# A change to a kernel

A Trainium2 kernel in raw Bass. Each change is traced through the code before it is run; then its result is given, and at the end why.

## The inputs

From the reference program:

~~~python
D_MODEL = 1024
BATCH = 1
SEQ = 512
DEPTH = 1
CHUNK = 64
MIX_WIDTH = D_MODEL
GM_WIDTH = MIX_WIDTH // 2
GM_BLOCK = 128
GM_GROUPS = 4
GM_CH = GM_WIDTH // GM_GROUPS
MLA_HEADS = 8
QK_NOPE = 64
QK_ROPE = 32
QK_DIM = QK_NOPE + QK_ROPE
V_DIM = 64
MLA_WIDTH = MLA_HEADS * V_DIM
Q_LORA = 384
KV_LORA = 256
ROPE_THETA = 10000.0
Q_BLOCK = 128
IN_COLS = 2 * GM_WIDTH + Q_LORA + KV_LORA + QK_ROPE
N_EXPERTS = 64
TOP_K = 8
N_GROUPS = 8
TOPK_GROUPS = 4
EXPERT_FF = 256
SHARED_FF = 256
ROUTED_SCALE = 2.5
EXPERT_BLOCK = 8
EPS = 1e-6
kernel_name = "hybrid_gmlp_mla_moe_adaln_trunk"
_drawn_inputs = setup_inputs
def setup_inputs(seed: int = 0) -> dict:
    key = jax.random.key(seed)
    ks = jax.random.split(key, 32)
    L, D = DEPTH, D_MODEL
    def nrm(k, shape, scale):
        return jax.random.normal(k, shape, dtype=jnp.float32) * scale
    def gain(k, shape):
        return 1.0 + 0.02 * jax.random.normal(k, shape, dtype=jnp.float32)
    offset = jax.random.randint(ks[2], (BATCH, 1), 0, 256, dtype=jnp.int32) * CHUNK
    positions = offset + jnp.arange(SEQ, dtype=jnp.int32)[None, :]
    return {
        "x": nrm(ks[0], (BATCH, SEQ, D), 1.0),
        "c": nrm(ks[1], (BATCH, D), 1.0),
        "positions": positions,
        "norm_mix_g": gain(ks[3], (L, D)),
        "norm_ffn_g": gain(ks[4], (L, D)),
        "w_ada": nrm(ks[5], (L, D, 6 * D), 0.5 * D ** -0.5),
        "b_ada": nrm(ks[6], (L, 6 * D), 0.02),
        "w_in": nrm(ks[7], (L, D, IN_COLS), D ** -0.5),
        "gm_ln_g": gain(ks[8], (L, GM_GROUPS, GM_CH)),
        "gm_ln_b": nrm(ks[9], (L, GM_GROUPS, GM_CH), 0.02),
        "gm_ws": nrm(ks[10], (L, GM_GROUPS, GM_BLOCK, GM_BLOCK), GM_BLOCK ** -0.5),
        "gm_bs": gain(ks[11], (L, GM_GROUPS, GM_BLOCK)),
        "q_a_g": gain(ks[12], (L, Q_LORA)),
        "w_q_up": nrm(ks[13], (L, Q_LORA, MLA_HEADS * QK_DIM), Q_LORA ** -0.5),
        "kv_a_g": gain(ks[14], (L, KV_LORA)),
        "w_kv_up": nrm(ks[15], (L, KV_LORA, MLA_HEADS * (QK_NOPE + V_DIM)), KV_LORA ** -0.5),
        "q_norm_g": gain(ks[16], (L, QK_DIM)),
        "k_norm_g": gain(ks[17], (L, QK_DIM)),
        "out_norm_g": gain(ks[18], (L, MIX_WIDTH)),
        "w_out": nrm(ks[19], (L, MIX_WIDTH, D), MIX_WIDTH ** -0.5),
        "w_router": nrm(ks[20], (L, D, N_EXPERTS), D ** -0.5),
        "router_bias": nrm(ks[21], (L, N_EXPERTS), 0.01),
        "w_exp_gate": nrm(ks[22], (L, N_EXPERTS, D, EXPERT_FF), D ** -0.5),
        "w_exp_up": nrm(ks[23], (L, N_EXPERTS, D, EXPERT_FF), D ** -0.5),
        "w_exp_down": nrm(ks[24], (L, N_EXPERTS, EXPERT_FF, D), EXPERT_FF ** -0.5),
        "w_sh_gate": nrm(ks[25], (L, D, SHARED_FF), D ** -0.5),
        "w_sh_up": nrm(ks[26], (L, D, SHARED_FF), D ** -0.5),
        "w_sh_down": nrm(ks[27], (L, SHARED_FF, D), SHARED_FF ** -0.5),
    }
def setup_inputs(seed=0):
    import zlib
    import numpy as np
    out = dict(_drawn_inputs(seed))
    spreads = {}
    factors = {'norm_mix_g': 4.232,
     'gm_ln_g': 27.906,
     'gm_ln_b': 32.392,
     'gm_bs': 23.117,
     'q_a_g': 8.0,
     'kv_a_g': 4.703,
     'q_norm_g': 5.923,
     'k_norm_g': 8.0,
     'out_norm_g': 3.948,
     'norm_ffn_g': 2.926}
    for name, (base, spread) in spreads.items():
        noise = np.random.default_rng([zlib.crc32(name.encode()), seed]).standard_normal(out[name].shape)
        drawn = base * np.exp(spread * noise) if base else spread * noise
        out[name] = __import__('jax').numpy.asarray(drawn.astype(out[name].dtype))
    for name, factor in factors.items():
        out[name] = (out[name] * factor).astype(out[name].dtype)
    return out
~~~

## The kernel

This version passes the check below. Parts that the changes do not touch are left out, as marked.

~~~python
from contextlib import ExitStack
import numpy as np
import concourse.bass as bass
from concourse import mybir
F32 = mybir.dt.float32
F32R = mybir.dt.float32r
I32 = mybir.dt.int32
ALU = mybir.AluOpType
ACT = mybir.ActivationFunctionType
AX = mybir.AxisListType
P = 128
KB = 1024
# ... lines 13 to 25 left out
def trunk_kernel(nc, a, out):
    S, D = a["x"].shape[1:]
    T = S // P
    C = D // P
# ... lines 30 to 42 left out
    NE, _, FF = a["w_exp_gate"].shape[1:]
    FC = FF // P
    EG = NE // N_GROUPS
    BANK = 512
    ADA = a["w_ada"].shape[2] // BANK
    ADA_FIRST = 4
    HK = C // 2
    MAXX = 32
# ... lines 51 to 54 left out
    out_rows = out.rearrange("b s d -> (b s) d")
    with ExitStack() as ctx:
# ... lines 57 to 59 left out
        def at(name, kb, shape, dt=F32):
            return nc.alloc_sbuf_tensor_at(name, shape, dt, offset=base + int(kb * KB))
        def sem(name):
            return ctx.enter_context(nc.semaphore(name))
        bank = [ctx.enter_context(nc.psum_tensor(f"bank{i}", [P, BANK], F32)) for i in range(8)]
# ... lines 65 to 70 left out
        ada_w = [at(f"ada_w{i}", kb, [P, C, BANK]) for i, kb in enumerate((94, 110, 40))]
        h = at("h_sb", 126, [P, T, D])
        hT = at("hT", 143, [P, C, S])
        first_w = [at(f"first_w{i}", kb, [P, HK, D]) for i, kb in enumerate((94, 110, 167, 40))]
        acc_sh1 = at("acc_sh1", 159, [P, D])
        acc_g1 = at("acc_g1", 28, [P, D])
        bias0 = [at(f"bias0_{i}", kb, [P, BANK]) for i, kb in enumerate((19.5, 21.5, 16))]
# ... lines 78 to 96 left out
        w_kv_high = [at(f"w_kv_high{i}", kb, [P, H * KVD], F32R) for i, kb in enumerate((163, 89))]
        w_kv_low = at("w_kv_low", 135, [P, KC, H * KVD], F32R)
        latT_high = at("latT_high", 56, [P, QC + KC, S], F32R)
        latT_low = [at(f"latT_low{i}", kb, [P, S], F32R) for i, kb in enumerate((66, 68, 70, 21, 93))]
# ... lines 101 to 107 left out
        w_out = [at(f"w_out{i}", kb, [P, C // 2, D]) for i, kb in enumerate((40, 143))]
        w_out_high = [at(f"w_out_high{i}", kb, [P, C // 4, D], F32R) for i, kb in enumerate((96, 104, 112, 16))]
        w_out_low = [at(f"w_out_low{i}", kb, [P, C // 2, D], F32R) for i, kb in enumerate((40, 143))]
        mixT_high = [at(f"mixT_high{i}", kb, [P, C, 2 * P], F32R) for i, kb in enumerate((159, 80))]
        mixT_low = [at(f"mixT_low{i}", kb, [P, C, 2 * P], F32R) for i, kb in enumerate((167, 88))]
# ... lines 113 to 121 left out
        shared = at("shared_rows", 32, [P, D])
        sco = at("sco", 151, [P, T, NE])
        bia = at("bia", 152, [P, T, NE])
        rep = at("rep", 153, [P, T, NE])
        m8 = at("m8", 154, [P, T * N_GROUPS, 8])
        cge = at("cge", 32, [P, T, N_GROUPS, N_GROUPS])
        cgt = at("cgt", 33, [P, T, N_GROUPS, N_GROUPS])
        comb = at("comb", 34, [P, T, NE])
        gsum = at("gsum", 150.25, [P, T, N_GROUPS])
        gmask = at("gmask", 150.375, [P, T, N_GROUPS])
        gneg = at("gneg", 150.5, [P, T, N_GROUPS])
        grank = at("grank", 150.625, [P, T, N_GROUPS])
        v8 = at("v8", 150.75, [P, T, 8])
        wsum = at("wsum", 150.9375, [P, T])
# ... lines 136 to 144 stand in the diff
        D_AT = (72, 80, 175.5, 120)
        w_gu = [[at(f"w_gu{half}_{i}", kb, [P, 2, HC, FF]) for i, kb in enumerate(GU_AT[half])] for half in range(2)]
        w_d = [at(f"w_d{i}", kb, [P, FC, D]) for i, kb in enumerate(D_AT)]
        gu_low = [[at(f"gu_low{half}_{i}", kb, [P, 2, HC, FF], F32R) for i, kb in enumerate(GU_AT[half])] for half in range(2)]
        d_low = [at(f"d_low{i}", kb, [P, FC, D], F32R) for i, kb in enumerate(D_AT)]
        gu_high = [at(f"gu_high{half}", kb, [P, 2, HC, FF], F32R) for half, kb in enumerate((16, 88))]
        d_high = at("d_high", 112, [P, FC, D], F32R)
        oute = [at(f"oute{i}", 159 + 4 * i, [P, D]) for i in range(2)]
        pay = at("pay", 96, [P, T, NE, 2])
        selm = at("selm", 100, [P, T, NE])
        posm = at("posm", 101, [P, T, NE])
        onehot = at("onehot", 134, [P, T, P])
# ... lines 157 to 161 left out
        xe = [at(f"xe{i}", kb, [P, D + NE]) for i, kb in enumerate((141.75, 146, 167, 171.25))]
# ... lines 163 to 190 left out
        cact = small("cact", [P, C])
        acc = [small(f"ada_acc{i}", [P, BANK]) for i in range(3)]
# ... lines 193 to 223 left out
        list_i = small("list_i", [P, 2 * MAXX], I32)
        list_f = small("list_f", [P, 2 * MAXX])
        row_tab = small("row_tab", [P, T], I32)
# ... lines 227 to 230 left out
        b_col = [small("b_sh1_col", [P, C]), small("b_g1_col", [P, C])]
        sh1_col = small("sh1_col", [P, C])
        g1_col = small("g1_col", [P, C])
        ld = {n: sem("ld_" + n) for n in ("x", "c", "pos", "gmix", "gffn", "small", "ws", "wlat", "wv", "wu", "wq", "wr", "wsh", "wsd")}
        ld_ada = [sem(f"ld_ada{i}") for i in range(3)]
        ld_first = [ld_ada[0], ld_ada[1], sem("ld_first2"), ld_ada[2], sem("ld_first3")]
        ld_wout = [sem("ld_wout0"), sem("ld_wout1")]
        (consts, dve_step, pool_step, silu_c, col_ok, col_mm, ada_dve, acc_ok, ada_mm, mod_ok, g1_ok,
         g2_ok, ss_ok, std_ok, h_ok, hT_tr, hT_raw, hT_ok, wsT_tr, wsT_ok, proj_mm, proj_ok) = (sem(n) for n in (
            "consts", "dve_step", "pool_step", "silu_c", "col_ok", "col_mm", "ada_dve", "acc_ok", "ada_mm",
# ... lines 241 to 253 left out
        (sgu_mm, ssilu_ok, shw_ok, shT_tr, shT_ok, sd_mm, sh_ok) = (sem(n) for n in (
            "sgu_mm", "ssilu_ok", "shw_ok", "shT_tr", "shT_ok", "sd_mm", "sh_ok"))
        wsd_ok = sem("wsd_ok")
        st_sh = sem("st_sh")
# ... lines 258 to 270 left out
        def num(E, d=0):
# ... lines 272 to 280 left out
        def first(E):
            return E[0] is None and E[1] == 0
        def unrolled(E, r):
            return E[0] is None and E[1] == r
        def wait(eng, s, value):
            if not isinstance(value, int) or value > 0:
                eng.wait_ge(s, value)
        apart_sem = {"sp": sem("sp_apart"), "pool": sem("pool_apart")}
# ... lines 289 to 299 left out
        def extra_blocks(eng, step):
            eng.wait_ge(list_ok, 2)
            n = eng.value_load(nextra[0:1, 0:1], min_val=0, max_val=MAXX)
            with eng.If(n > 0):
                with eng.Fori(0, n) as i:
                    step(i)
            return n
        def ada_buffer(j):
            n = j - ADA_FIRST
            return n % 3, 32 * (n // 3 + 1) + 16
        QK_EARLY = 8
        def head_bank(f):
            return (PT_BANK, PT_BANK + 1, SIDE)[f % 3] if f < QK_EARLY else SIDE
        def heads_of(i):
# ... lines 314 to 319 stand in the diff
            n, r = divmod(i - MIX_AT, 2)
            return n if r == 0 and 0 <= n < T else None
        def mixT_part(m, n):
            t, half = divmod(n, 2)
            return m[t // 2][:, half * 4:half * 4 + 4, t % 2 * P:(t % 2 + 1) * P]
# ... lines 325 to 330 stand in the diff
        w_ada_v = a["w_ada"][0].rearrange("(p c) n -> p c n", c=C)
        def bcast(ap, n):
            return ap.rearrange("l n -> (l n)").unsqueeze(0).to_broadcast([P, n])
        lat_cuts = [(n0, min(n0 + BANK, LAT)) for n0 in range(0, LAT, BANK)]
        NL = len(lat_cuts)
        V0 = T * NL
        U0 = V0 + T
        NI = T * H
        EXTRA0 = NE // 4
        HW = HC // 2
        SPLIT = (HC, HC - 1)
        ups = [(w_q_high[:], w_q_low[:], w_q[:])] + [(w_kv_high[c][:], w_kv_low[:, c], w_kv[:, c]) for c in range(KC)]
        block = ctx.enter_context(nc.Block())
        @block.sync
        def _(sp):
            sp.dma_start(cT[:], a["c"].rearrange("b (p c) -> p (b c)", c=C)).then_inc(ld["c"], 16)
            w_in_v = a["w_in"][0].rearrange("(p c) n -> p c n", c=C)
            for n in range(ADA_FIRST):
                s, k0 = divmod(n, 2)
                src = w_ada_v[:, k0 * HK:(k0 + 1) * HK, s * D:(s + 1) * D]
                if n < ADA_FIRST - 1:
                    sp.dma_start(first_w[n][:], src).then_inc(ld_first[n], 16)
                else:
                    for c in range(0, HK, 2):
                        sp.dma_start(first_w[n][:, c:c + 2], src[:, c:c + 2]).then_inc(ld_first[n + c // 2], 16)
                if n == 0:
                    sp.dma_start(x[:], x_dram).then_inc(ld["x"], 16)
            sp.dma_start(w_lat[:], w_in_v[:, :, 2 * GW:]).then_inc(ld["wlat"], 16)
            sp.wait_ge(bias_zero, 1)
# ... lines 360 to 365 stand in the diff
                    sp.dma_start(w_v[:], w_in_v[:, :, GW:2 * GW]).then_inc(ld["wv"], 16)
                if j == ADA_FIRST + 4:
                    sp.wait_ge(hT_tr, 2 * T)
                    sp.dma_start(w_q[:], a["w_q_up"][0].rearrange("(p c) n -> p c n", c=QC)).then_inc(ld["wq"], 16)
                    sp.dma_start(w_kv[:], a["w_kv_up"][0].rearrange("(p c) n -> p c n", c=KC)).then_inc(ld["wq"], 16)
            sp.wait_ge(ada_dve, ADA)
            sp.dma_start(w_u[:], w_in_v[:, :, 0:GW]).then_inc(ld["wu"], 16)
            w_out_v = a["w_out"][0].rearrange("(p c) n -> p c n", c=C)
            sp.wait_ge(qk_ok, T)
            sp.dma_start(gffn[:], bcast(a["norm_ffn_g"], D)).then_inc(ld["gffn"], 16)
            sp.wait_ge(proj_mm, U0 + T)
            for half in (1, 0):
# ... lines 378 to 382 left out
            for t in range(T - 1):
                sp.wait_ge(h2_ok, t + 1)
                sp.dma_start(h2_dram[t * P:(t + 1) * P, 0:D], h2[:, t]).then_inc(st_h2, 16)
                sp.dma_start(out_rows[t * P:(t + 1) * P, :], x[:, t]).then_inc(st_x, 16)
# ... lines 387 to 391 left out
            sp.dma_start(out_rows[(T - 1) * P:T * P, :], x[:, T - 1]).then_inc(st_x, 16)
            def load_gate_up(e, i, half):
                for m, w in enumerate(("w_exp_gate", "w_exp_up")):
                    src = a[w][0, bass.ds(e, 1)].rearrange("o (p c) n -> p (o c) n", c=C)[:, half * HC:(half + 1) * HC, :]
                    sp.dma_start(w_gu[half][i][:, m], src).then_inc(ld_gu[half][i], 16)
            def load_down(e, i):
                src = a["w_exp_down"][0, bass.ds(e, 1)].rearrange("o (p c) n -> p (o c) n", c=FC)
# ... lines 399 to 404 left out
            def step(E):
                if unrolled(E, 3):
# ... lines 407 to 411 left out
                if unrolled(E, 0):
# ... lines 413 to 416 left out
                if unrolled(E, 1):
                    sp.wait_ge(rt_mm, 1)
                down_step(after(E, -1))
                if unrolled(E, 3):
# ... lines 421 to 423 left out
            def extra(i):
                e = sp.value_load(list_i[0:1, bass.ds(i, 1)], min_val=0, max_val=NE - 1)
# ... lines 426 to 435 left out
        def _(pool):
# ... lines 437 to 456 left out
            for n, i in enumerate((3, 2, 0, 1)):
# ... lines 458 to 466 left out
            pool.wait_ge(mod_ok, ADA - ADA_FIRST)
# ... lines 468 to 471 left out
            pool.wait_ge(st_h2, 16 * T)
            last_row = pool.to_reg(S - 1)
            def gather(rows, i):
                apart(pool, "pool")
                pool.indirect_dma_start(xe[i][:], None, h2_dram, bass.IndirectOffsetOnAxis(ap=rows, axis=0),
                                        bounds_check=last_row, oob_is_err=False).then_inc(ld_xe[i], 16)
            def scatter(rows, i):
                apart(pool, "pool")
                pool.indirect_dma_start(out_rows, bass.IndirectOffsetOnAxis(ap=rows, axis=0), oute[i][:], None,
                                        bounds_check=last_row, oob_is_err=False, compute_op=ALU.add).then_inc(st_y, 16)
            pool.wait_ge(wts_ok, 1)
            pool.dma_start(h2_dram.rearrange("(t p) d -> p t d", p=P)[:, :, D:D + NE], wts[:]).then_inc(st_w, 16)
# ... lines 484 to 490 stand in the diff
            add_shared(0)
            pool.wait_ge(src_ok, 1)
            pool.wait_ge(st_w, 16)
            gather(src_tab[:, 0:1], 0)
            gather(src_tab[:, 1:2], 1)
            add_shared(1)
            pool.wait_ge(sgu_mm, T)
            pool.iota(eblk[:, 0], pattern=[[0, 3], [1, NE]], base=0, channel_multiplier=0, allow_small_or_imprecise_dtypes=True)
            pool.iota(eblk[:, 1], pattern=[[P, 3], [0, NE]], base=P, channel_multiplier=0, allow_small_or_imprecise_dtypes=True).then_inc(pool_step, 1)
            gather(src_tab[:, 2:3], 2)
            gather(src_tab[:, 3:4], 3)
            add_shared(2)
            add_shared(3)
            pool.wait_ge(st_sh, 16 * T)
# ... lines 505 to 512 left out
                    pool.wait_ge(st_y, 16 * e)
                scatter(src_tab[:, e:e + 1], e % 2)
            def extra(i):
                pool.wait_ge(idx_ok, i + 1)
                gather(src_x[:], 0)
                pool.wait_ge(oute_ok, i + (NE + 1))
                pool.wait_ge(st_y, i * 16 + 16 * NE)
                scatter(src_x[:], 0)
            extra_blocks(pool, extra)
        @block.tensor
        def _(pe):
            def three_passes(dst, xh, xl, wh, wl, start, stop):
# ... lines 525 to 530 stand in the diff
                for c in range(C):
                    last = pe.matmul(bank[s][:, c:c + 1], acc_s[:, c::C], ones[:, 0:1], start=True, stop=True)
                last.then_inc(col_mm, 1)
            def ada_sum(j):
                n = j - ADA_FIRST
                pe.wait_ge(acc_ok, n + 1)
                if n >= 2:
                    pe.wait_ge(mod_ok, n - 1)
                pe.matmul(bank[j % 2][:], ones[:], acc[n % 3][:], start=True, stop=True).then_inc(ada_mm, 1)
            def h_transposes(t):
                pe.wait_ge(h_ok, t + 1)
                for half in range(2):
                    i = 2 * t + half
                    if i >= 4:
                        pe.wait_ge(hT_raw, i - 3)
                    for c4 in range(4):
                        last = pe.transpose(bank[4 + i % 4][:, c4 * P:(c4 + 1) * P], h[:, t, half * 4 + c4::C], ident[:])
                    last.then_inc(hT_tr, 1)
            def projection(i, t, w, n0, n1):
                if i >= 4:
                    pe.wait_ge(proj_ok, i - 3)
                for c in range(C):
                    if i == 0:
                        pe.wait_ge(hT_ok, c + 1)
# ... lines 555 to 565 stand in the diff
            for t in range(T):
                for m, (n0, n1) in enumerate(lat_cuts):
                    projection(t * NL + m, t, w_lat, n0, n1)
                    if t and m == 0:
                        ada_sum(ADA_FIRST + t - 1)
                if t == 2:
                    pe.wait_ge(consts, 11)
                    for g in range(GG):
                        last = pe.transpose(bank[6][:, g * GB:(g + 1) * GB], ws_low[:, g, :], ident[:])
                    last.then_inc(wsT_tr, 1)
            ada_sum(ADA_FIRST + T - 1)
            pe.wait_ge(ld["wv"], 16)
            for t in range(T):
                projection(V0 + t, t, w_v, 0, GW)
                ada_sum(ADA_FIRST + T + t)
# ... lines 581 to 589 left out
            pe.wait_ge(mod_ok, ADA - ADA_FIRST)
# ... lines 591 to 613 left out
            def head_transposes(f):
                t, r = divmod(f, 4)
                s, half = divmod(r, 2)
# ... lines 617 to 631 left out
            def scores(i):
                t, hd = divmod(i, H)
# ... lines 634 to 638 left out
            def prob_transposes(i):
                t, hd = divmod(i, H)
# ... lines 641 to 648 left out
            def weighted_values(i):
                t, hd = divmod(i, H)
# ... lines 651 to 656 left out
            def mixed_transposes(n):
                t, half = divmod(n, 2)
# ... lines 659 to 697 left out
            def out_projection(t):
                tokens = slice(t % 2 * P, (t % 2 + 1) * P)
                for m in range(2):
                    i = 2 * t + m
                    cols = slice(m * BANK, (m + 1) * BANK)
# ... lines 703 to 749 left out
            def shared_down(t):
                pe.wait_ge(shT_ok, t + 1)
                if t == 2:
                    pe.wait_ge(shw_ok, T)
                if t in (1, 3):
                    pe.wait_ge(sh_ok, t)
                for m in range(2):
                    for j in range(FC):
                        last = pe.matmul(bank[shared_banks(t)[m]][:], hwT[:, j, :], ws_d[:, j, m * BANK:(m + 1) * BANK], start=(j == 0), stop=(j == FC - 1))
                last.then_inc(sd_mm, 1)
            def indices(e, n):
                pe.wait_ge(oh_ok, n + 1)
                for t in range(T):
                    last = pe.matmul(bank[6][:, 0:2], onehot[:, t, :], pay[:, t, bass.ds(e, 1), :].rearrange("p o c -> p (o c)"), start=(t == 0), stop=(t == T - 1))
# ... lines 764 to 770 left out
                last.then_inc(xeT_tr, 1)
            def gate_up(i, slot, n, before):
                pe.wait_ge(xe_low_ok, times(n, 2) + 2)
                wait(pe, hw_ok, before)
                for half in range(2):
                    pe.wait_ge(gu_low_ok[half], n + 1)
                    for c in range(HC):
                        if c >= SPLIT[half]:
                            last = pe.matmul(bank[2 + i][:], xeT_raw[i][:, half * HC + c, :], w_gu[half][slot][:, :, c, :], start=False, stop=c == HC - 1)
                            continue
                        last = three_passes(bank[2 + i][:], xeT_high[i][:, half * HC + c, :], xeT_low[i][:, half * HC + c, :],
                                            gu_high[half][:, :, c, :], gu_low[half][slot][:, :, c, :], half == 0 and c == 0, False)
# ... lines 783 to 788 stand in the diff
                last.then_inc(hwT_tr, 1)
            def down(slot, n):
                pe.wait_ge(d_low_ok, n + 1)
                pe.wait_ge(hwT_low_ok, n + 1)
                wait(pe, oute_ok, n)
                for m in range(2):
                    cols = slice(m * BANK, (m + 1) * BANK)
                    for j in range(FC):
                        last = three_passes(bank[4 + m][:], hwT_high[:, j, :], hwT_low[:, j, :], d_high[:, j, cols], d_low[slot][:, j, cols], j == 0, j == FC - 1)
                last.then_inc(d_mm, 1)
            def rows_T_of(E):
                rows_T(E[1] % 4, times(fours(E), 16), num(E))
            def gate_up_of(E):
                gate_up(E[1] % 2, E[1] % 4, num(E), num(E, -1))
# ... lines 803 to 819 left out
            shared_down(0)
# ... lines 821 to 824 left out
            pe.wait_ge(flip_set, 1)
            pe.matmul(bank[1][:, P:P + NE], flip[:], found_T[:, NE:2 * NE], start=True, stop=True).then_inc(flip_mm, 1)
            shared_hT(1)
            shared_down(1)
            pe.wait_ge(shw_ok, 2)
            shared_half(3, 0)
            pe.wait_ge(src_ok, 1)
            rows_T_of((None, 0))
            shared_half(3, 1).then_inc(sgu_mm, 1)
            shared_hT(2)
            pe.wait_ge(sh_ok, 2)
            gate_up_of((None, 0))
# ... lines 837 to 853 stand in the diff
                e = pe.value_load(list_i[0:1, bass.ds(i, 1)], min_val=0, max_val=NE - 1)
                n = i + NE
                indices(e, i)
                rows_T(0, i * 16 + 16 * (NE // 4 + 1), n)
                gate_up(0, 0, n, n)
                hidden_T(0, n)
                down(0, n)
            extra_blocks(pe, extra)
        @block.scalar
        def _(act):
            act.dma_start(posi[:], a["positions"].rearrange("b (t p) -> p (b t)", p=P), allow_slow_non_contiguous=True).then_inc(ld["pos"], 16)
            act.dma_start(gmix_col[:], a["norm_mix_g"].rearrange("l (p c) -> p (l c)", c=C)).then_inc(ld["gmix"], 16)
            for s in range(2):
                act.dma_start(b_col[s][:], a["b_ada"][:, s * D:(s + 1) * D].rearrange("l (p c) -> p (l c)", c=C)).then_inc(ld["gmix"], 16)
            act.wait_ge(ld["c"], 16)
            act.activation(cact[:], cT[:], ACT.Silu).then_inc(silu_c, 1)
            def copy_mod(j):
                act.wait_ge(ada_mm, j - ADA_FIRST + 1)
                act.copy(mod[:, j // 2, j % 2 * BANK:(j % 2 + 1) * BANK], bank[j % 2][:]).then_inc(mod_ok, 1)
# ... lines 873 to 882 left out
            def hT_copy(t):
                for half in range(2):
                    act.wait_ge(hT_tr, 2 * t + half + 1)
                    act.copy(hT[:, half * 4:half * 4 + 4, t * P:(t + 1) * P], bank[4 + (2 * t + half) % 4][:].rearrange("p (c n) -> p c n", c=4)).then_inc(hT_raw, 1)
# ... lines 887 to 912 left out
            for t in range(T):
                for m, (n0, n1) in enumerate(lat_cuts):
                    i = t * NL + m
                    act.wait_ge(proj_mm, i + 1)
                    act.copy(lat[:, t, n0:n1], bank[2 + i % 4][:, 0:n1 - n0]).then_inc(proj_ok, 1)
                    if t and m == 0:
                        copy_mod(ADA_FIRST + t - 1)
                if t == 0:
                    load_smalls()
            copy_mod(ADA_FIRST + T - 1)
# ... lines 923 to 926 left out
            for t in range(T):
                for s, (n0, n1) in enumerate(((0, QL), (QL, QL + KL))):
# ... lines 929 to 932 left out
            for high, _, whole in ups:
                act.copy(high, whole).then_inc(wup_high_ok, 1)
# ... lines 935 to 937 left out
            for t in range(T):
                gelu(v, V0 + t, t)
                copy_mod(ADA_FIRST + T + t)
# ... lines 941 to 948 left out
            def up_copies(t, s):
                for m in (2 * s, 2 * s + 1):
                    i = 4 * t + m
                    act.wait_ge(up_mm, i + 1)
                    if s == 0:
                        act.copy(q[:, t, m * HH:(m + 1) * HH, :], bank[i % UP_BANKS][:, 0:HH * QD].rearrange("p (h d) -> p h d", h=HH)).then_inc(up_ok, 1)
                    else:
                        src = bank[i % UP_BANKS][:].rearrange("p (h d) -> p h d", h=HH)
                        act.copy(k[:, t, (m - 2) * HH:(m - 1) * HH, 0:NOPE], src[:, :, 0:NOPE])
                        act.copy(vv[:, t, (m - 2) * HH:(m - 1) * HH, :], src[:, :, NOPE:KVD]).then_inc(up_ok, 1)
# ... lines 959 to 967 left out
            def u_copy(t):
                act.wait_ge(proj_mm, U0 + t + 1)
                act.copy(u[:, t, :], bank[SIDE][:, 0:GW]).then_inc(proj_ok, 1)
# ... lines 971 to 985 left out
            def head_copy(f):
                t, r = divmod(f, 4)
                s, half = divmod(r, 2)
                act.wait_ge(qkT_tr, f + 1)
                act.copy((qT, kT)[s][0:QD, half * 4:half * 4 + 4, t * P:(t + 1) * P], bank[head_bank(f)][0:QD, :].rearrange("p (h n) -> p h n", h=4)).then_inc(qkT_ok, 1)
            for f in range(QK_EARLY):
                head_copy(f)
            def exponential(i):
                t, hd = divmod(i, H)
# ... lines 995 to 999 left out
            def prob_copy(i):
                t, hd = divmod(i, H)
# ... lines 1002 to 1004 left out
                act.copy(probT[i % NQB][:, 0:(t + 1) * P], bank[PT_BANK + i % NTB][:, 0:(t + 1) * P]).then_inc(pT_ok, 1)
# ... lines 1006 to 1028 left out
            def mixed_high(n):
                act.wait_ge(mixT_tr, n + 1)
                act.copy(mixT_part(mixT_high, n), mixT_bank(n).rearrange("p (c n) -> p c n", c=4)).then_inc(mixT_high_ok, 1)
# ... lines 1032 to 1056 left out
            for t in range(T):
                if t == 1:
                    std2(T - 1)
                for half in range(2):
                    i = 2 * t + half
                    act.wait_ge(h2T_tr, i + 1)
                    act.copy(h2T[:, half * 4:half * 4 + 4, t * P:(t + 1) * P], bank[4 + i % 2][:].rearrange("p (c n) -> p c n", c=4)).then_inc(h2T_ok, 1)
# ... lines 1064 to 1070 left out
            def shared_hT_copy(t):
# ... lines 1072 to 1074 left out
                act.copy(hwT[:], bank[7][:, 0:FC * P].rearrange("p (j n) -> p j n", j=FC)).then_inc(shT_ok, 1)
            def gate_up_high(half, i, loads, n):
                act.wait_ge(ld_gu[half][i], loads)
                wait(act, (gu_mm0, gu_mm)[half], n)
                for m in range(2):
                    act.copy(gu_high[half][:, m, 0:SPLIT[half]], w_gu[half][i][:, m, 0:SPLIT[half]]).then_inc(gu_high_ok[half], 1)
            def down_high(i, loads, n):
                act.wait_ge(ld_d[i], loads)
                wait(act, d_mm, n)
                for m in range(2):
                    act.copy(d_high[:, m], w_d[i][:, m]).then_inc(d_high_ok, 1)
            def row_weights(E):
                b = E[1] % 4
                act.wait_ge(ld_xe[b], times(fours(E), 16))
                act.copy(slots[b][:, 1:2], xe[b][:, bass.ds(num(E, D), 1)]).then_inc(w_ok, 1)
            def rows_high(i, n):
                act.wait_ge(xeT_tr, n + 1)
                for m in range(2):
                    rows = bank[m][:].rearrange("p (c n) -> p c n", c=HC)
                    n0, n1 = m * HC, m * HC + SPLIT[m]
                    if SPLIT[m] < HC:
                        act.copy(xeT_raw[i][:, n1:(m + 1) * HC, :], rows[:, SPLIT[m]:HC])
                    act.copy(xeT_high[i][:, n0:n1, :], rows[:, 0:SPLIT[m]]).then_inc(xe_high_ok, 1)
# ... lines 1098 to 1101 left out
            def hidden_high(n):
                act.wait_ge(hwT_tr, n + 1)
                wait(act, d_mm, n)
                act.copy(hwT_high[:], bank[7][:, 0:FC * P].rearrange("p (j n) -> p j n", j=FC)).then_inc(hwT_high_ok, 1)
            def gate_up_high_of(half, E):
                gate_up_high(half, E[1] % 4, times(fours(E), 32), num(E))
            def down_high_of(E):
                down_high(E[1] % 4, times(fours(E), 16 * FC), num(E))
            def rows_high_of(E):
                if not (E[0] is None and E[1] < 2):
                    act.wait_ge(gu_mm, num(E, -1))
                row_weights(E)
# ... lines 1114 to 1123 stand in the diff
            gate_up_high_of(0, (None, 0))
            gate_up_high_of(1, (None, 0))
            shared_silu(0)
            shared_silu(1)
            shared_hT_copy(0)
            act.wait_ge(wts_ok, 1)
            shared_out(0)
            shared_silu(2)
            shared_hT_copy(1)
            shared_out(1)
            act.wait_ge(src_ok, 1)
            rows_high_of((None, 0))
            shared_silu(3)
            shared_hT_copy(2)
            gate_up_high_of(0, (None, 1))
            rows_high_of((None, 1))
            gate_up_high_of(1, (None, 1))
            shared_out(2)
            shared_hT_copy(3)
            act.wait_ge(shw_ok, T)
# ... lines 1144 to 1154 stand in the diff
                    silu(E1[1] % 2, num(E1), num(E1, -1))
                if exists(E2):
                    rows_high_of(E2)
                if exists(E2) and not first(E):
                    gate_up_high_of(1, E2)
                if exists(E1):
                    down_high_of(E1)
            every_expert(act, step)
            def extra(i):
                n = i + NE
                gate_up_high(0, 0, i * 32 + 32 * (EXTRA0 + 1), n)
                gate_up_high(1, 0, i * 32 + 32 * (EXTRA0 + 1), n)
                down_high(0, i * (16 * FC) + 16 * FC * (EXTRA0 + 1), n)
                rows_high(0, n)
                silu(0, n, n)
                hidden_high(n)
            extra_blocks(act, extra)
        @block.vector
        def _(dve):
            steps = [0]
            def link(ins):
                steps[0] += 1
                ins.then_inc(dve_step, 1)
                dve.wait_ge(dve_step, steps[0])
# ... lines 1179 to 1185 stand in the diff
                    elif n == ADA_FIRST - 1 and c % 2 == 0:
                        dve.wait_ge(ld_first[n + c // 2], 16)
                    if kc == 0:
# ... lines 1189 to 1195 stand in the diff
                    dve.wait_ge(col_ok, s + 1)
                dve.engine_nop().then_inc(ada_dve, 1)
            dve.wait_ge(silu_c, 1)
            first_block(0)
            dve.wait_ge(ld["pos"], 16)
            dve.wait_ge(consts, 5)
            link(dve.tensor_copy(posf[:], posi[:]))
            link(dve.tensor_tensor(ang[:], posf[:].unsqueeze(2).to_broadcast([P, T, RH]), freq[:].unsqueeze(1).to_broadcast([P, T, RH]), ALU.mult))
            link(dve.tensor_scalar(turns[:], ang[:], float(1.0 / (2 * np.pi)), MAGIC, ALU.mult, ALU.add))
            link(dve.tensor_scalar(turns[:], turns[:], -MAGIC, None, ALU.add))
            for piece in TWO_PI:
                link(dve.scalar_tensor_tensor(ang[:], turns[:], -piece, ang[:], ALU.mult, ALU.add))
            link(dve.tensor_scalar(ang[:], ang[:], PI_BELOW, -PI_BELOW, ALU.min, ALU.max))
            link(dve.scalar_tensor_tensor(turns[:], ang[:], -1.0, ang[:], ALU.mult, ALU.max))
            dve.tensor_scalar(turns[:], turns[:], -1.0, float(np.pi / 2), ALU.mult, ALU.add).then_inc(ang_ok, 1)
            dve.wait_ge(std_ok, STD_X)
            dve.reciprocal(ss[:], ss[:]).then_inc(rstd_ok, 1)
# ... lines 1213 to 1222 stand in the diff
            for c in range(C):
                dve.tensor_scalar(hT[:, c, :], hT[:, c, :], g1_col[:, c:c + 1], sh1_col[:, c:c + 1], ALU.mult, ALU.add).then_inc(hT_ok, 1)
            def ada_block(j):
                n = j - ADA_FIRST
                buf, loads = ada_buffer(j)
                dve.wait_ge(ld_ada[buf], loads)
                if n >= 3:
                    dve.wait_ge(ada_mm, n - 2)
                w = ada_w[buf]
                link(dve.scalar_tensor_tensor(acc[n % 3][:], w[:, 0, :], cact[:, 0:1], bias0[buf][:], ALU.mult, ALU.add))
                for c in range(1, C):
                    ins = dve.scalar_tensor_tensor(acc[n % 3][:], w[:, c, :], cact[:, c:c + 1], acc[n % 3][:], ALU.mult, ALU.add)
# ... lines 1235 to 1239 left out
            def lat_sums(t):
                dve.wait_ge(proj_ok, NL * (t + 1))
                link(dve.tensor_tensor_reduce(lsq[:, 0:QL], lat[:, t, 0:QL], lat[:, t, 0:QL], 1.0, 0.0, ALU.mult, ALU.add, latss[:, t, 0:1]))
                last = dve.tensor_tensor_reduce(lsq[:, 0:KL], lat[:, t, QL:QL + KL], lat[:, t, QL:QL + KL], 1.0, 0.0, ALU.mult, ALU.add, latss[:, t, 1:2])
# ... lines 1244 to 1247 left out
            ada_block(ADA_FIRST)
            for t in range(T):
                ada_block(ADA_FIRST + 1 + t)
# ... lines 1251 to 1256 left out
            for j in range(ADA_FIRST + T + 1, ADA):
                ada_block(j)
            for i, (high, low, whole) in enumerate(ups):
# ... lines 1260 to 1274 left out
            def layer_norm(t):
# ... lines 1276 to 1280 left out
                dve.tensor_tensor(v[:, t, :], v[:, t, :], ln_b[:], ALU.add).then_inc(v_ok, 1)
# ... lines 1282 to 1288 left out
            link(dve.tensor_reduce(kbias[:], ksq[:], AX.X, ALU.add))
# ... lines 1290 to 1295 left out
            dve.tensor_tensor(kr[:, :, RH:ROPE], krt[2][:], krt[3][:], ALU.add)
            link(dve.tensor_scalar(kbias[:], kbias[:], 1.0 / QD, EPS, ALU.mult, ALU.add))
            def qk_sums(t):
                for s in range(2):
                    dve.wait_ge(sq_ok, 2 * t + s + 1)
                    dve.tensor_reduce(qkss[:, s, t, :], sq[s][:], AX.X, ALU.add).then_inc(ssq_ok, 1)
            def qk_norm(t):
# ... lines 1303 to 1317 left out
                link(dve.tensor_tensor(z2, rt[2][:], rt[3][:], ALU.add))
# ... lines 1319 to 1322 left out
            def gated(g):
# ... lines 1324 to 1326 left out
                dve.scalar_tensor_tensor(mixed[:, :, g * P:(g + 1) * P], bank[SIDE][:].rearrange("p (t n) -> p t n", t=T), bsT[:, g:g + 1],
                                         u[:, :, g * P:(g + 1) * P], ALU.add, ALU.mult).then_inc(gate_ok, 1)
            def row_max(i):
                t, hd = divmod(i, H)
# ... lines 1331 to 1352 left out
            for i in range(NI):
# ... lines 1354 to 1361 left out
                if i == T:
                    dve.wait_ge(ld["gffn"], 16)
                    dve.wait_ge(mod_ok, ADA - ADA_FIRST)
                    dve.scalar_tensor_tensor(mod[:, G2], mod[:, G2], 1.0, gffn[:], ALU.add, ALU.mult).then_inc(g2_ok, 1)
# ... lines 1366 to 1381 left out
            link(dve.tensor_copy(row_tab[:], tok[:]))
            def residual(t):
                for m in range(2):
                    i = 2 * t + m
                    cols = slice(m * BANK, (m + 1) * BANK)
# ... lines 1387 to 1389 left out
                    link(dve.tensor_tensor(x[:, t, cols], x[:, t, cols], xtmp[:, cols], ALU.add))
                dve.tensor_tensor_reduce(h2[:, t], x[:, t], x[:, t], 1.0, 0.0, ALU.mult, ALU.add, ss[:, t:t + 1]).then_inc(ss2_ok, 1)
            def norm2(t):
# ... lines 1393 to 1395 left out
                dve.tensor_tensor(h2[:, t], h2[:, t], mod[:, SH2], ALU.add).then_inc(h2_ok, 1)
# ... lines 1397 to 1404 left out
            link(dve.tensor_tensor(bia[:], sco[:], rbias[:].unsqueeze(1).to_broadcast([P, T, NE]), ALU.add))
            for i in range(T * N_GROUPS):
                t, g = divmod(i, N_GROUPS)
                last = dve.max(m8[:, i, :], bia[:, t, g * EG:(g + 1) * EG])
            link(last)
            link(dve.tensor_tensor(gsum[:].rearrange("p t g -> p (t g)"), m8[:, :, 0], m8[:, :, 1], ALU.add))
# ... lines 1411 to 1416 left out
            link(dve.tensor_reduce(grank[:], cge[:], AX.X, ALU.add))
# ... lines 1418 to 1422 left out
            link(dve.tensor_tensor(ge(bia), ge(bia), eb(gneg), ALU.add))
# ... lines 1424 to 1434 left out
            link(dve.tensor_reduce(wsum[:], comb[:], AX.X, ALU.add))
# ... lines 1436 to 1447 left out
            def index_rows(n):
                dve.wait_ge(idx_mm, n + 1)
                dve.tensor_scalar(src_x[:], bank[6][:, 0:1], BIG, None, ALU.add)
# ... lines 1451 to 1453 left out
            def gate_up_low(half, i, n):
                for m in range(2):
                    dve.wait_ge(gu_high_ok[half], times(n, 2) + (m + 1))
                    k0 = SPLIT[half]
                    last = lowered(gu_low[half][i][:, m, 0:k0], w_gu[half][i][:, m, 0:k0], gu_high[half][:, m, 0:k0])
# ... lines 1459 to 1477 left out
            def out_copy(i, n, stores):
                dve.wait_ge(d_mm, n + 1)
                wait(dve, st_y, stores)
                for m in range(2):
                    cols = slice(m * BANK, (m + 1) * BANK)
                    last = dve.tensor_tensor(oute[i][:, cols], bank[4 + m][:], mod[:, GATE2, cols], ALU.mult)
# ... lines 1484 to 1510 left out
            link(dve.tensor_tensor(later[:], later[:], found_T[:, 0:NE], ALU.add))
            dve.tensor_scalar(src_tab[:], later[:], -1.0, LAST, ALU.mult, ALU.add).then_inc(src_ok, 1)
# ... lines 1513 to 1519 left out
            link(dve.scalar_tensor_tensor(posm[:], pos, 1.0, selm[:], ALU.add, ALU.mult))
            dve.tensor_copy(pay[:, :, :, 1], wts[:])
            dve.tensor_scalar(pay[:, :, :, 0], tok[:].unsqueeze(2).to_broadcast([P, T, NE]), -BIG, None, ALU.add)
            dve.tensor_scalar(posm[:], posm[:], -1.0, None, ALU.add)
# ... lines 1524 to 1528 left out
            link(dve.tensor_tensor_scan(runs[:], flag[:], zero[:], 0.0, ALU.add, ALU.add))
# ... lines 1530 to 1533 left out
            for s in range(2):
                link(dve.tensor_tensor_reduce(ltmp[:], flag[:], eblk[:, s].rearrange("p b e -> p (b e)"), 1.0, 0.0, ALU.mult, ALU.add, lcol[:, s:s + 1]))
            for s in range(2):
                last = dve.tensor_scalar(lmat[0:MAXX, s, :], ident[0:MAXX, 0:MAXX], lcol[0:MAXX, s:s + 1], None, ALU.mult)
# ... lines 1538 to 1546 left out
            gate_up_low_of(1, (None, 2))
            dve.wait_ge(list_mm, 1)
            dve.tensor_copy(list_i[:], bank[6][:, 0:2 * MAXX])
            dve.tensor_copy(list_f[:], bank[6][:, 0:2 * MAXX]).then_inc(list_ok, 1)
            def step(E):
                E1, E2 = after(E, 1), after(E, 2)
                hidden_low(num(E))
                if exists(E2) and not first(E):
                    gate_up_low_of(0, E2)
                if exists(E1):
                    hidden(E1[1] % 4, E1[1] % 2, num(E1))
                if exists(E2):
# ... lines 1559 to 1564 stand in the diff
            every_expert(dve, step)
            def extra(i):
                e = dve.value_load(list_i[0:1, bass.ds(i, 1)], min_val=0, max_val=NE - 1)
                n = i + NE
                dve.wait_ge(st_y, i * 16 + 16 * NE)
                dve.tensor_scalar(posx[:], posm[:, :, bass.ds(e, 1)].rearrange("p t o -> p (t o)"), list_f[:, bass.ds(i + MAXX, 1)], None, ALU.subtract).then_inc(posx_ok, 1)
                dve.wait_ge(posx_ok, i + 1)
                one_hot(posx[:].unsqueeze(2))
                index_rows(i)
                gate_up_low(0, 0, n)
                gate_up_low(1, 0, n)
                down_low(0, n)
# ... lines 1577 to 1593 left out
~~~

## The check

Each version is built for the chip and then run in the instruction-level simulator with its race detector on. The run must end, and the outputs must be finite and agree with the reference within bounds. A version can fail by a data race, a semaphore race, a deadlock, NaN or inf, wrong values, a read of memory that it has not written, or a refusal by the build. The simulator fills memory that was never written with NaN and refuses most reads of bytes that still belong to an earlier tile.

## Change 1, to the kernel above

~~~diff
--- before.py
+++ after.py
@@ -136,9 +136,9 @@
         zero = at("zero", 160.5, [P, 3 * NE])
         flag = at("flag", 161.25, [P, 3 * NE])
         runs = at("runs", 162, [P, 3 * NE])
-        lcol = at("lcol", 163.75, [P, 2])
-        lmat = at("lmat", 163.5, [P, 2, MAXX])
-        ltmp = at("ltmp", 162.75, [P, 3 * NE])
+        lcol = at("lcol", 141.375, [P, 2])
+        lmat = at("lmat", 141, [P, 2, MAXX])
+        ltmp = at("ltmp", 150.25, [P, 3 * NE])
         eblk = at("eblk", 159, [P, 2, 3, NE])
         HC = C // 2
         GU_AT = ((40, 48, 24, 0), (56, 64, 102, 8))
@@ -314,6 +314,7 @@
             return i + 6 if i >= 4 else {1: 8, 3: 9}.get(i)
         def values_of(i):
             return {0: 2, 2: 3}.get(i)
+        DIRECT = ((), (3,), (3,), (1, 3))
         GATE_AT = 10
         MIX_AT = 25
         def mixed_group(i):
@@ -325,6 +326,8 @@
         def mixT_bank(n):
             return bank[SIDE if n < T else n][:]
         UP_BANKS = 7
+        def shared_rows(t):
+            return shared if t < T - 1 else oute[1]
         def shared_banks(t):
             return ((3, 2), (3, 2), (4, 5), (4, 5))[t]
         x_dram = a["x"].rearrange("b (t p) d -> p (b t) d", p=P)
@@ -360,6 +363,8 @@
             for j in range(ADA_FIRST, ADA):
                 i, _ = ada_buffer(j)
                 sp.wait_ge(ada_dve, (1, 2, 4)[i] if j < ADA_FIRST + 3 else j - 2)
+                if 0 < j - ADA_FIRST < 3:
+                    sp.wait_ge(col_mm, (1, 3)[i - 1])
                 sp.dma_start(ada_w[i][:], w_ada_v[:, :, j * BANK:(j + 1) * BANK]).then_inc(ld_ada[i], 16)
                 sp.dma_start(bias0[i][0:1, :], a["b_ada"][:, j * BANK:(j + 1) * BANK]).then_inc(ld_ada[i], 16)
                 if j == ADA_FIRST + 2:
@@ -484,7 +489,7 @@
             def add_shared(t):
                 pool.wait_ge(sh_ok, t + 1)
                 apart(pool, "pool")
-                pool.indirect_dma_start(out_rows, bass.IndirectOffsetOnAxis(ap=row_tab[:, t:t + 1], axis=0), shared[:], None,
+                pool.indirect_dma_start(out_rows, bass.IndirectOffsetOnAxis(ap=row_tab[:, t:t + 1], axis=0), shared_rows(t)[:], None,
                                         bounds_check=last_row, oob_is_err=False, compute_op=ALU.add).then_inc(st_sh, 16)
             pool.wait_ge(h2T_tr, 2 * T)
             pool.wait_ge(st_x, 16 * T)
@@ -525,6 +530,15 @@
                 pe.matmul(dst, xh, wh, start=start, stop=False)
                 pe.matmul(dst, xh, wl, start=False, stop=False)
                 return pe.matmul(dst, xl, wh, start=False, stop=stop)
+            def column_direct(n):
+                s, k0 = divmod(n, 2)
+                for k, c in enumerate(DIRECT[n]):
+                    at_col = C * (n % 2 + k + 1)
+                    pe.wait_ge(ld_first[n + c // 2 if n == ADA_FIRST - 1 else n], 16)
+                    kc = k0 * HK + c
+                    for j in range(C):
+                        last = pe.matmul(bank[2 * s][:, at_col + j:at_col + j + 1], first_w[n][:, c, j::C], cact[:, kc:kc + 1], start=True, stop=True)
+                return last
             def column_sums(s):
                 acc_s = (acc_sh1, acc_g1)[s]
                 pe.wait_ge(col_ok, s + 1)
@@ -555,11 +569,15 @@
                     last = pe.matmul(bank[2 + i % 4][:, 0:n1 - n0], hT[:, c, t * P:(t + 1) * P], w[:, c, n0:n1], start=(c == 0), stop=(c == C - 1))
                 last.then_inc(proj_mm, 1)
             pe.wait_ge(consts, 3)
+            pe.wait_ge(silu_c, 1)
+            column_direct(1).then_inc(col_mm, 1)
             h_transposes(0)
             h_transposes(1)
             column_sums(0)
+            column_direct(2)
             h_transposes(2)
             h_transposes(3)
+            column_direct(3).then_inc(col_mm, 1)
             column_sums(1)
             pe.wait_ge(ld["wlat"], 16)
             pe.wait_ge(hT_raw, 2 * T)
@@ -783,6 +801,8 @@
                     last.then_inc((gu_mm0, gu_mm)[half], 1)
             def hidden_T(i, n):
                 pe.wait_ge(hw_ok, n + 1)
+                if isinstance(n, int) and n == 0:
+                    pe.wait_ge(shT_ok, T)
                 wait(pe, hwT_low_ok, n)
                 for j in range(FC):
                     last = pe.transpose(bank[7][:, j * P:(j + 1) * P], hw[i][:, j::FC], ident[:])
@@ -837,17 +857,19 @@
             rows_T_of((None, 1))
             shared_down(2)
             shared_hT(3)
-            gate_up_of((None, 1))
-            shared_down(3)
             pe.wait_ge(lmat_ok, 1)
             pe.matmul(bank[6][:, 0:2 * MAXX], ones[0:MAXX, :], lmat[0:MAXX], start=True, stop=True).then_inc(list_mm, 1)
-            pe.wait_ge(sh_ok, T)
+            gate_up_of((None, 1))
             def step(E):
                 hidden_T(E[1] % 2, num(E))
                 if exists(after(E, 1)) and not first(E):
                     gate_up_of(after(E, 1))
+                if first(E):
+                    shared_down(3)
                 if exists(after(E, 2)):
                     rows_T_of(after(E, 2))
+                if first(E):
+                    pe.wait_ge(sh_ok, T)
                 down(E[1] % 4, num(E))
             every_expert(pe, step)
             def extra(i):
@@ -1114,10 +1136,10 @@
                 rows_high(E[1] % 2, num(E))
             def shared_out(t):
                 act.wait_ge(sd_mm, t + 1)
-                if t:
+                if 0 < t < T - 1:
                     act.wait_ge(st_sh, 16 * t)
                 for m in range(2):
-                    last = act.copy(shared[:, m * BANK:(m + 1) * BANK], bank[shared_banks(t)[m]][:])
+                    last = act.copy(shared_rows(t)[:, m * BANK:(m + 1) * BANK], bank[shared_banks(t)[m]][:])
                 last.then_inc(sh_ok, 1)
             act.wait_ge(h2_ok, T)
             act.wait_ge(st_h2, 16 * T)
@@ -1144,11 +1166,12 @@
             down_high_of((None, 0))
             silu(0, 0, 0)
             gate_up_high_of(0, (None, 2))
-            shared_out(3)
             gate_up_high_of(1, (None, 2))
             def step(E):
                 E1, E2 = after(E, 1), after(E, 2)
                 hidden_high(num(E))
+                if first(E):
+                    shared_out(3)
                 if exists(E2) and not first(E):
                     gate_up_high_of(0, E2)
                 if exists(E1):
@@ -1179,7 +1202,8 @@
             def first_block(n):
                 s, k0 = divmod(n, 2)
                 acc_s, w = (acc_sh1, acc_g1)[s], first_w[n]
-                for c in range(HK):
+                rest = [c for c in range(HK) if c not in DIRECT[n]]
+                for c in rest:
                     kc = k0 * HK + c
                     if n < ADA_FIRST - 1 and c == 0:
                         dve.wait_ge(ld_first[n], 16)
@@ -1189,7 +1213,7 @@
                         ins = dve.tensor_scalar(acc_s[:], w[:, c, :], cact[:, kc:kc + 1], None, ALU.mult)
                     else:
                         ins = dve.scalar_tensor_tensor(acc_s[:], w[:, c, :], cact[:, kc:kc + 1], acc_s[:], ALU.mult, ALU.add)
-                    if kc < C - 1:
+                    if not (k0 and c == rest[-1]):
                         link(ins)
                 if k0:
                     ins.then_inc(col_ok, 1)
@@ -1213,10 +1237,15 @@
             for n in range(1, ADA_FIRST):
                 first_block(n)
             dve.wait_ge(ld["gmix"], 48)
-            dve.wait_ge(col_mm, 1)
-            dve.tensor_tensor(sh1_col[:], bank[0][:, 0:C], b_col[0][:], ALU.add)
             dve.wait_ge(col_mm, 2)
-            link(dve.tensor_tensor(g1_col[:], bank[1][:, 0:C], b_col[1][:], ALU.add))
+            link(dve.tensor_tensor(sh1_col[:], bank[0][:, 2 * C:3 * C], b_col[0][:], ALU.add))
+            dve.tensor_tensor(sh1_col[:], bank[0][:, 0:C], sh1_col[:], ALU.add)
+            dve.wait_ge(col_mm, 3)
+            link(dve.tensor_tensor(g1_col[:], bank[2][:, C:2 * C], b_col[1][:], ALU.add))
+            for n in (2, 3):
+                link(dve.tensor_tensor(g1_col[:], bank[2][:, n * C:(n + 1) * C], g1_col[:], ALU.add))
+            dve.wait_ge(col_mm, 4)
+            link(dve.tensor_tensor(g1_col[:], bank[1][:, 0:C], g1_col[:], ALU.add))
             dve.scalar_tensor_tensor(g1_col[:], g1_col[:], 1.0, gmix_col[:], ALU.add, ALU.mult).then_inc(g1_ok, 1)
             dve.wait_ge(g1_ok, 1)
             dve.wait_ge(hT_raw, 2 * T)
@@ -1559,6 +1588,8 @@
                     rows_low_of(E2)
                 if exists(E2) and not first(E):
                     gate_up_low_of(1, E2)
+                if unrolled(E, 1):
+                    dve.wait_ge(st_sh, 16 * T)
                 out_copy(E[1] % 2, num(E), times(num(E, -1), 16))
                 if exists(E1):
                     down_low(E1[1] % 4, num(E1))
~~~

### Trace

1. Hunks in order.
- `lcol`, `lmat`, `ltmp` move to 141.375, 141 and 150.25 KB.
- `DIRECT` is added: first-weight chunks taken off VectorE.
- `shared_rows(t)` is added; tile 3 uses `oute[1]`.
- SP gains `col_mm` waits for j = 5, 6.
- Pool's `add_shared` source becomes `shared_rows(t)`.
- `column_direct` is added, writing `bank[2*s]`.
- The PE prologue gets direct calls, so `col_mm` now ends at 4.
- `hidden_T` gets a `shT_ok` wait at n = 0.
- The list matmul (bank 6) moves before `gate_up_of((None, 1))`; `shared_down(3)` and the `sh_ok` wait move into step 0.
- ScalarE's `shared_out(3)` moves into step 0 with no `st_sh` wait.
- `first_block` skips `DIRECT` chunks; its link condition changes.
- VectorE's column sums are rewritten.
- VectorE waits `st_sh` 64 before `out_copy` of expert 1.

2. Moved tiles. `lmat` is 2*32*4 = 256 bytes, 141 to 141.25; `lcol` is 8 bytes at 141.375. `xe[0]` is 4352 bytes, 141.75 to 146, and `xe[1]` is 146 to 150.25. `ltmp` is 768 bytes, 150.25 to 151, ending where `sco` begins. It covers `gsum` through `wsum`, which are VectorE's router temporaries. Their last uses precede the many linked VectorE steps before `ltmp`. The tiles of lines 157 to 161 are left out, so the emptiness of 141 to 141.75 cannot be confirmed, and no visible tile lies there at that time.

3. Which columns does `column_direct` write? n=1: s=0, `at_col` = 8*(1+0+1) = 16, bank 0 [16:24]. n=2: s=1, 8, bank 2 [8:16]. n=3: 16 and 24, bank 2 [16:32]. VectorE reads `bank[0][:, 2*C:3*C]`, `bank[2][:, C:2*C]`, then n = 2, 3, giving [16:24] and [24:32]. All match. Each matmul has stationary `first_w[n][:, c, j::C]` of [128, 128] and moving `cact[:, kc:kc+1]`, so output partition m column j is feature 8m+j, the layout `column_sums` makes. Each is fp32 into PSUM with start=True and nothing accumulates across them; by the Trainium skill's PSUM page `first_mm` clears bits and not data, so neighbouring columns survive.

4. Is every chunk counted once? n=0: 0..3 on VectorE. n=1: rest [0,1,2], direct 3. n=2: rest [0,1,2], direct 3. n=3: rest [0,2], direct 1, 3. Waits for n=3: c=0 takes `ld_first[3]`, c=2 takes `ld_first[4]`, both kept. PE waits `ld_first[3]` for c=1 and `ld_first[4]` for c=3. The unlinked instruction is c=2 for n=1 and n=3, and it carries `col_ok`. For n=0 and n=2 every instruction is linked. Nothing is lost.

5. Could a buffer be overwritten while PE still reads it? `first_w[1]` shares 110 KB with `ada_w[1]`; SP at j=5 waits `ada_dve` 2 and `col_mm` 1, posted by the last matmul of `column_direct(1)`. `first_w[3]` shares 40 KB with `ada_w[2]`; j=6 waits `ada_dve` 4 and `col_mm` 3, posted after `column_direct(3)`. `first_w[2]` at 167 has its PE read before that same 3. `first_w[0]` has no direct reader, so j=4 needs nothing. The later increments of `ld_ada[1]` and `ld_ada[2]` come after PE's waits on them for the same reason, so no mixed increments meet those waits.

6. `col_mm` counts: direct(1) 1, sums(0) 2, direct(3) 3, sums(1) 4. VectorE at 2 reads bank 0 while PE writes bank 1, bank 2 or the transposes' banks 4 to 7. At 3 it reads bank 2 while PE writes bank 1. At 4 it reads bank 1. The first projection writes bank 2 only after `hT_ok`, which follows `g1_ok`. `ada_sum(4)` in bank 0 needs `acc_ok`, later still. Each VectorE add has one PSUM input. The read-modify-writes of `g1_col` are linked, as is the first `sh1_col` write. The second `sh1_col` add is followed by several linked VectorE steps and the `g1_ok` wait before `hT` uses it. `cact` is covered by `silu_c`.

7. List matmul. It waits `lmat_ok`, now before `gate_up_of((None, 1))`. VectorE's `gate_up_low_of(1, (None, 2))` does need that gate-up, but the printed `lmat` construction stands before it and needs `eblk`, whose pool iota comes after a wait for `sgu_mm` T. PE posts that earlier. The line incrementing `lmat_ok` is left out. No printed line makes a cycle.

8. Step 0 on PE: `hidden_T(0)` writes bank 7, which `shared_hT_copy(3)` reads. The new `shT_ok` T wait covers it. `shared_down(3)` needs `shT_ok` 4 and `sh_ok` 3, and ScalarE posts both before its step loop. ScalarE's `gate_up_high_of` for expert 2 needs `gu_mm0` and `gu_mm` of 2; PE's gate-up of expert 1 precedes. Then `hidden_high(0)` needs `hwT_tr` 1, and `shared_out(3)` needs `sd_mm` 4, both given before PE waits `sh_ok` 4. No cycle. `down(0)` writes banks 4 and 5 only after that wait. Whether `hwT` shares bytes with `hwT_high` is in left-out lines.

9. `oute[1]` spans 163 to 167. The old `lmat` family has left it; `runs` ends at 162.75. ScalarE writes after `sd_mm` 4. Pool reads after `sh_ok` 4. VectorE's first `out_copy` into it is expert 1, after `wait_ge(st_sh, 16 * T)`. Total 64 needs all four scatters, so that count cannot be met early. Pool's `add_shared(3)` precedes its expert scatters, so VectorE's wait does not block it.

10. Are `add_shared(2)` and `add_shared(3)` ordered? Formerly `shared_out(3)` waited `st_sh` 48; now it waits nothing. The Trainium skill's DMA page says that two DMAs through one engine are not ordered, and that an accumulate beside another access of the same bytes loses writes. Here the rows come from `row_tab` columns 2 and 3, a copy of the token numbers, which should be disjoint tiles of 128 rows. Sources are `shared` and `oute[1]`, also disjoint. ScalarE does not rewrite `shared` afterwards. The bytes therefore do not collide. Any ordering added by `apart` is left out.

11. Weighing. No certain fault follows from a printed line. The riskiest new accesses are PE's reads of `first_w`, closed by `sp.wait_ge(col_mm, (1, 3)[i - 1])`, and the early use of `oute[1]`, closed by `dve.wait_ge(st_sh, 16 * T)`. The remaining risk is the pair of shared scatters, possible only if their row sets are treated as overlapping, and the unseen occupants of 141 KB. The forecast is a pass.

Verdict before the run: it passes the check (chance of passing: 75 in 100).

### Result

The version passed the check. It also gave the right result on a Trainium2 chip.

## Why change 1 passed

A near version failed with a data race:

~~~text
PsumBankConflict: PSUM bank conflict (core 0): DVE READ(bank1) and the earlier PE WRITE(bank1) both use PSUM bank 1, partitions 0-31, and nothing orders them: the earlier instruction is PE instruction #80 and engine DVE is only synchronized with PE instructions through #72.
Prior Instruction I-1310 :  PE Matmult out=[dt.float32@bank1_set+7:[[512, 128], [1, 1]]] in=[dt.float32@ones_207_set:[[128, 128], [1, 1]], dt.float32@acc_g1_64_set+7:[[1024, 128], [8, 128]]] start_tensor_calc=True stop_tensor_calc=True tile_size=(128, 128) tile_position=(0, 0)  update:S[col_mm]++1
[cut]
~~~

From that version to this one:

~~~diff
--- before.py
+++ after.py
@@ -538,5 +538,5 @@
                     kc = k0 * HK + c
                     for j in range(C):
-                        last = pe.matmul(bank[s][:, at_col + j:at_col + j + 1], first_w[n][:, c, j::C], cact[:, kc:kc + 1], start=True, stop=True)
+                        last = pe.matmul(bank[2 * s][:, at_col + j:at_col + j + 1], first_w[n][:, c, j::C], cact[:, kc:kc + 1], start=True, stop=True)
                 return last
             def column_sums(s):
@@ -1242,7 +1242,7 @@
             dve.tensor_tensor(sh1_col[:], bank[0][:, 0:C], sh1_col[:], ALU.add)
             dve.wait_ge(col_mm, 3)
-            link(dve.tensor_tensor(g1_col[:], bank[1][:, C:2 * C], b_col[1][:], ALU.add))
+            link(dve.tensor_tensor(g1_col[:], bank[2][:, C:2 * C], b_col[1][:], ALU.add))
             for n in (2, 3):
-                link(dve.tensor_tensor(g1_col[:], bank[1][:, n * C:(n + 1) * C], g1_col[:], ALU.add))
+                link(dve.tensor_tensor(g1_col[:], bank[2][:, n * C:(n + 1) * C], g1_col[:], ALU.add))
             dve.wait_ge(col_mm, 4)
             link(dve.tensor_tensor(g1_col[:], bank[1][:, 0:C], g1_col[:], ALU.add))
~~~

The riskiest point is VectorE reading the direct sums for `g1_col` at `col_mm` 3. PE goes straight from `column_direct(3)` to `column_sums(1)`, which writes `bank[1][:, 0:C]`. Its wait, `col_ok` 2, was posted by VectorE before those reads, so it holds nothing back. The line that keeps this right is the destination `bank[2 * s]`: the s=1 direct sums lie in bank 2, and VectorE touches bank 1 only after `col_mm` 4.

The near version used `bank[s]`, so the direct columns and the column sums shared bank 1. The message names the pair's PE side: instruction #80, output `bank1_set+7`, input `acc_g1`, update `col_mm`. That is the last of the eight matmuls of `column_sums(1)`. VectorE was synchronized through #72, eight instructions earlier, the end of `column_direct(3)`. The message does not name the VectorE instruction; likely it is a `bank[1]` read after `col_mm` 3.

The columns are disjoint, but the Trainium skill's PSUM page makes the bank and quadrant the unit, not the address, and says such an overlap raises an error on trn2. For s=0, bank 0 is safe: after `col_mm` 2 PE writes only banks other than bank 0 (the direct sums, transposes, column sums and first projections) until `ada_sum`. The near version on a chip: not run.

The trace in hindsight. The forecast was right. Step 6 decided it: "At 3 it reads bank 2 while PE writes bank 1" is exactly the separation the near version lacked. It stated this without spelling out that `col_ok` 2 does not delay PE. One false phrase, in step 10: "now it waits nothing"; `shared_out(3)` still has `act.wait_ge(sd_mm, t + 1)`, that is 4, and loses only the `st_sh` 48 wait. The final ranking named `first_w` and `oute[1]` as riskiest and passed over the bank split. Steps 2, 7, 8 and 10 rested partly on left-out lines: tiles near 141 KB, the `lmat_ok` increment, `hwT` placement and `apart`. The simulator pass settles these doubts for the checker; the chip run shows a right result, not each ordering.

To carry over. When partial sums are moved to PE and read by VectorE at an intermediate semaphore count, list the PE matmuls (transposes included) issued after that count and check that none writes the bank and quadrant being read, even at other columns, unless PE is first ordered after that read, for example by a wait for an increment on the read itself or on a later VectorE compute instruction.
